# Re-timing of the dense-half expert choice, its softmax steps and the Scalar engine jobs beside them

A Trainium2 kernel in raw Bass, reviewed for correctness before it was run.

## The reference

~~~python
import math
import jax, jax.numpy as jnp
from jax import lax
import numpy as np
D_MODEL = 1024
BATCH = 1
SEQ = 512
DEPTH = 1
MIX_WIDTH = D_MODEL
SGU_WIDTH = MIX_WIDTH // 2
SGU_HEADS = 4
SGU_HEAD_DIM = SGU_WIDTH // SGU_HEADS
SGU_CHUNK = 128
RET_WIDTH = MIX_WIDTH - SGU_WIDTH
RET_HEADS = 4
RET_HEAD_DIM = RET_WIDTH // RET_HEADS
RET_CHUNK = 128
ROPE_BASE = 10000.0
IN_WIDTH = 2 * SGU_WIDTH + 4 * RET_WIDTH
IN_SPLITS = (SGU_WIDTH, 2 * SGU_WIDTH, 2 * SGU_WIDTH + RET_WIDTH,
             2 * SGU_WIDTH + 2 * RET_WIDTH, 2 * SGU_WIDTH + 3 * RET_WIDTH)
PEER_HEADS = 8
PEER_N_KEYS = 128
PEER_N_EXPERTS = PEER_N_KEYS * PEER_N_KEYS
PEER_TOPK = 16
PEER_QUERY_DIM = 256
PEER_KEY_DIM = PEER_QUERY_DIM // 2
PEER_TOKEN_BLOCK = 128
LN_EPS = 1e-5
GN_EPS = 1e-5
DEEPNORM_ALPHA = (2.0 * DEPTH) ** 0.25
DEEPNORM_BETA = (8.0 * DEPTH) ** -0.25
kernel_name = "hybrid_sgu_retention_peer_deepnorm"
def _layer_norm(x, w, b):
    xf = x.astype(jnp.float32)
    mu = xf.mean(-1, keepdims=True)
    var = jnp.square(xf - mu).mean(-1, keepdims=True)
    return ((xf - mu) * lax.rsqrt(var + LN_EPS) * w + b).astype(x.dtype)
def _rotary(x):
    s, dh = x.shape[1], x.shape[-1]
    half = dh // 2
    inv = ROPE_BASE ** (-jnp.arange(half, dtype=jnp.float32) / half)
    ang = jnp.arange(s, dtype=jnp.float32)[:, None] * inv[None, :]
    cos = jnp.cos(ang)[:, None, :]
    sin = jnp.sin(ang)[:, None, :]
    x1, x2 = x[..., :half], x[..., half:]
    return jnp.concatenate([x1 * cos - x2 * sin, x1 * sin + x2 * cos], -1).astype(x.dtype)
def _spatial_gating_group(u, v, ln_w, ln_b, w_s, b_s):
    u = jax.nn.gelu(u, approximate=False)
    v = _layer_norm(jax.nn.gelu(v, approximate=False), ln_w, ln_b)
    b, s, w = v.shape
    c = s // SGU_CHUNK
    vr = v.reshape(b, c, SGU_CHUNK, SGU_HEADS, SGU_HEAD_DIM)
    mixed = jnp.einsum('hlm,bcmhd->bclhd', w_s, vr) + b_s.T[None, None, :, :, None]
    return u * mixed.reshape(b, s, w).astype(u.dtype)
def _retention_one_direction(q, k, v, log_g, include_diag):
    b, h, s, dk = q.shape
    dv = v.shape[-1]
    L = RET_CHUNK
    c = s // L
    q = q.reshape(b, h, c, L, dk)
    k = k.reshape(b, h, c, L, dk)
    v = v.reshape(b, h, c, L, dv)
    pos = jnp.arange(L, dtype=jnp.float32)
    diff = pos[:, None] - pos[None, :]
    mask = (diff >= 0) if include_diag else (diff > 0)
    decay = jnp.where(mask[None], jnp.exp(jnp.maximum(diff, 0.0)[None] * log_g[:, None, None]), 0.0)
    scores = jnp.einsum('bhcld,bhcmd->bhclm', q, k) * decay[None, :, None]
    o_inner = jnp.einsum('bhclm,bhcmv->bhclv', scores, v)
    k_w = jnp.exp((L - 1 - pos)[None, :] * log_g[:, None])
    chunk_state = jnp.einsum('bhcld,bhclv->bhcdv', k * k_w[None, :, None, :, None], v)
    g_chunk = jnp.exp(L * log_g)[:, None, None]
    def step(state, s_c):
        return g_chunk * state + s_c, state
    _, prev = lax.scan(step, jnp.zeros_like(chunk_state[:, :, 0]), jnp.moveaxis(chunk_state, 2, 0))
    prev = jnp.moveaxis(prev, 0, 2)
    q_w = jnp.exp((pos + 1.0)[None, :] * log_g[:, None])
    o_cross = jnp.einsum('bhcld,bhcdv->bhclv', q * q_w[None, :, None, :, None], prev)
    return (o_inner + o_cross).reshape(b, h, s, dv)
def _retention_group(q, k, v, g, decay_fwd, decay_bwd, gn_w):
    b, s, _ = q.shape
    out_dtype = q.dtype
    q = _rotary(q.reshape(b, s, RET_HEADS, RET_HEAD_DIM))
    k = _rotary(k.reshape(b, s, RET_HEADS, RET_HEAD_DIM)) * (RET_HEAD_DIM ** -0.5)
    v = v.reshape(b, s, RET_HEADS, RET_HEAD_DIM)
    q, k, v = (t.transpose(0, 2, 1, 3) for t in (q, k, v))
    lg_f = jax.nn.log_sigmoid(decay_fwd.astype(jnp.float32))
    lg_b = jax.nn.log_sigmoid(decay_bwd.astype(jnp.float32))
    o_f = _retention_one_direction(q, k, v, lg_f, True)
    flip = lambda t: jnp.flip(t, axis=2)
    o_b = flip(_retention_one_direction(flip(q), flip(k), flip(v), lg_b, False))
    o = (o_f + o_b).transpose(0, 2, 1, 3).astype(jnp.float32)
    mu = o.mean(-1, keepdims=True)
    var = jnp.square(o - mu).mean(-1, keepdims=True)
    on = ((o - mu) * lax.rsqrt(var + GN_EPS)).reshape(b, s, RET_WIDTH) * gn_w
    return (jax.nn.silu(g.astype(jnp.float32)) * on).astype(out_dtype)
def _peer(h, w_q, sub_keys, u_tab, v_tab):
    b, s, d = h.shape
    q = (h @ w_q).reshape(b, s, PEER_HEADS, 2, PEER_KEY_DIM)
    scores = jnp.einsum('bshpd,hpnd->bshpn', q, sub_keys)
    top_s, top_i = lax.top_k(scores, PEER_TOPK)
    cand_s = top_s[..., 0, :, None] + top_s[..., 1, None, :]
    cand_i = top_i[..., 0, :, None] * PEER_N_KEYS + top_i[..., 1, None, :]
    cand_s = cand_s.reshape(b, s, PEER_HEADS, PEER_TOPK * PEER_TOPK)
    cand_i = cand_i.reshape(b, s, PEER_HEADS, PEER_TOPK * PEER_TOPK)
    best_s, best_pos = lax.top_k(cand_s, PEER_TOPK)
    expert_idx = jnp.take_along_axis(cand_i, best_pos, axis=-1)
    gates = jax.nn.softmax(best_s.astype(jnp.float32), axis=-1)
    n_blocks = (b * s) // PEER_TOKEN_BLOCK
    n_sel = PEER_HEADS * PEER_TOPK
    xb = h.reshape(n_blocks, PEER_TOKEN_BLOCK, d)
    ib = expert_idx.reshape(n_blocks, PEER_TOKEN_BLOCK, n_sel)
    gb = gates.reshape(n_blocks, PEER_TOKEN_BLOCK, n_sel).astype(h.dtype)
    def block(args):
        xt, it, gt = args
        act = jax.nn.gelu(jnp.einsum('td,ted->te', xt, u_tab[it]), approximate=False)
        return jnp.einsum('te,ted->td', gt * act, v_tab[it])
    out = lax.map(block, (xb, ib, gb))
    return out.reshape(b, s, d)
def setup_inputs(seed: int = 0) -> dict:
    key = jax.random.key(seed)
    ks = jax.random.split(key, 20)
    f32 = jnp.float32
    nrm = lambda k, shape, scale: jax.random.normal(k, shape, f32) * scale
    base_decay = jnp.asarray(np.log(2.0 ** (5.0 + np.arange(RET_HEADS)) - 1.0), f32)
    return {
        "x": jax.random.normal(ks[0], (BATCH, SEQ, D_MODEL), f32),
        "w_in": nrm(ks[1], (DEPTH, D_MODEL, IN_WIDTH), D_MODEL ** -0.5),
        "sgu_ln_w": 1.0 + nrm(ks[2], (DEPTH, SGU_WIDTH), 0.02),
        "sgu_ln_b": nrm(ks[3], (DEPTH, SGU_WIDTH), 0.02),
        "sgu_w_s": nrm(ks[4], (DEPTH, SGU_HEADS, SGU_CHUNK, SGU_CHUNK), SGU_CHUNK ** -0.5),
        "sgu_b": 1.0 + nrm(ks[5], (DEPTH, SGU_HEADS, SGU_CHUNK), 0.02),
        "ret_decay_fwd": base_decay[None] + nrm(ks[6], (DEPTH, RET_HEADS), 0.05),
        "ret_decay_bwd": base_decay[None] + nrm(ks[7], (DEPTH, RET_HEADS), 0.05),
        "ret_gn_w": 1.0 + nrm(ks[8], (DEPTH, RET_WIDTH), 0.02),
        "w_out": nrm(ks[9], (DEPTH, MIX_WIDTH, D_MODEL), DEEPNORM_BETA * MIX_WIDTH ** -0.5),
        "ln1_w": 1.0 + nrm(ks[10], (DEPTH, D_MODEL), 0.02),
        "ln1_b": nrm(ks[11], (DEPTH, D_MODEL), 0.02),
        "peer_w_q": nrm(ks[12], (DEPTH, D_MODEL, PEER_HEADS * PEER_QUERY_DIM), D_MODEL ** -0.5),
        "peer_sub_keys": nrm(ks[13], (DEPTH, PEER_HEADS, 2, PEER_N_KEYS, PEER_KEY_DIM), PEER_KEY_DIM ** -0.5),
        "peer_u": nrm(ks[14], (DEPTH, PEER_N_EXPERTS, D_MODEL), D_MODEL ** -0.5),
        "peer_v": nrm(ks[15], (DEPTH, PEER_N_EXPERTS, D_MODEL), DEEPNORM_BETA),
        "ln2_w": 1.0 + nrm(ks[16], (DEPTH, D_MODEL), 0.02),
        "ln2_b": nrm(ks[17], (DEPTH, D_MODEL), 0.02),
    }
def reference(x, w_in, sgu_ln_w, sgu_ln_b, sgu_w_s, sgu_b, ret_decay_fwd, ret_decay_bwd, ret_gn_w,
              w_out, ln1_w, ln1_b, peer_w_q, peer_sub_keys, peer_u, peer_v, ln2_w, ln2_b):
    for l in range(DEPTH):
        proj = x @ w_in[l]
        a_u, a_v, r_q, r_k, r_v, r_g = jnp.split(proj, IN_SPLITS, axis=-1)
        a_out = _spatial_gating_group(a_u, a_v, sgu_ln_w[l], sgu_ln_b[l], sgu_w_s[l], sgu_b[l])
        r_out = _retention_group(r_q, r_k, r_v, r_g, ret_decay_fwd[l], ret_decay_bwd[l], ret_gn_w[l])
        mixed = jnp.concatenate([a_out, r_out], axis=-1) @ w_out[l]
        h = _layer_norm(DEEPNORM_ALPHA * x + mixed, ln1_w[l], ln1_b[l])
        ffn = _peer(h, peer_w_q[l], peer_sub_keys[l], peer_u[l], peer_v[l])
        x = _layer_norm(DEEPNORM_ALPHA * h + ffn, ln2_w[l], ln2_b[l])
    return x
_drawn_inputs = setup_inputs
def setup_inputs(seed=0):
    import zlib
    import numpy as np
    out = dict(_drawn_inputs(seed))
    spreads = {}
    factors = {'sgu_ln_w': 3.209,
     'sgu_ln_b': 3.275,
     'sgu_b': 3.139,
     'ret_gn_w': 3.358,
     'ln2_w': 2.855,
     'ln2_b': 2.874}
    for name, (base, spread) in spreads.items():
        noise = np.random.default_rng([zlib.crc32(name.encode()), seed]).standard_normal(out[name].shape)
        drawn = base * np.exp(spread * noise) if base else spread * noise
        out[name] = __import__('jax').numpy.asarray(drawn.astype(out[name].dtype))
    for name, factor in factors.items():
        out[name] = (out[name] * factor).astype(out[name].dtype)
    return out
~~~

## The kernel before

This version passed the check below.

Parts that the change does not touch are left out, as marked.

~~~python
import numpy as np
import concourse.bass as bass
from concourse import mybir
from contextlib import ExitStack
P = 128
SEQ, D = 512, 1024
NT = SEQ // P
KC = D // P
GW = 512
HEADS = 4
PH, TOPK, NK = 8, 16, 128
RING = 6
TILE0 = 4
GATHERED = 2
GUNITS = GATHERED * PH
DENSE = (NT - GATHERED) * P
HALF = NK // 2
DRING = 8
FILL = list(range(16, HALF)) + list(range(16))
ROWS = GUNITS * TOPK
GROUPS = DENSE // 8
LAG = 2 * TOPK
ROUND_ROW = (70, 190)
PER_ROW = 32
def chosen_before(n):
    units = []
    if n == 0:
        units.append(1)
    if n % TOPK == 2 and n // TOPK + 2 < GUNITS:
        units.append(n // TOPK + 2)
    if n % 4 == 0 and n // 4 < DENSE // P * PH:
        units.append(GUNITS + n // 4)
    return units
BATCH = 4
HEAD_ORDER = list(range(TILE0, PH)) + list(range(TILE0))
ALPHA = 2.0 ** 0.25
EPS = 1e-5
SCALE = float(P) ** -0.5
STRIP = 2 * SEQ - P
NEG = -3.0e38
GV, GU, GQ, GK, GRV, GG = range(6)
GROUP_COL = {GV: 512, GU: 0, GQ: 1024, GK: 1536, GRV: 2048, GG: 2560}
WRING = 4
WPART = 4
def static_jobs():
    jobs = []
    def add(kind, *arg, by):
        jobs.append((kind, arg, by))
    def split(g, *parts):
        for c in parts:
            jobs.append(("split", (g, c), None))
    def transposed(t):
        add("xT", t, 0, by="dve")
        add("xT", t, 1, by="dve")
    transposed(0)
    split(GV, 0)
    transposed(1)
    split(GV, 1, 2, 3)
    for t in range(NT):
        add("gv", t, by="act")
        if t + 2 < NT:
            transposed(t + 2)
        if t in (1, 2):
            split(GU, 2 * (t - 1), 2 * (t - 1) + 1)
    add("wsT", by="act")
    for q in range(4):
        add("keysT", q, by="dve")
    for c in range(4):
        add("gu", c, by="act")
        if c < 2:
            split(GQ, 2 * c, 2 * c + 1)
    for h in range(HEADS):
        add("mix", h, by="dve")
    for i in range(2 * NT):
        w, t = divmod(i, NT)
        add("qk", w, t, by="dve")
        if i:
            add("qkT", *divmod(i - 1, NT), by="act")
        if t in (1, 2):
            split(GK + w, 2 * t - 2, 2 * t - 1)
    for t in range(NT):
        add("rv", t, by="act")
        if t == 0:
            add("qkT", 1, NT - 1, by="act")
        if t < 2:
            split(GG, 2 * t, 2 * t + 1)
    def score(h):
        for m in range(NT):
            add("score", h, m, by="dve")
    score(0)
    add("rg", 0, by="act")
    score(1)
    add("rg", 1, by="act")
    add("read", 0, by="dve")
    add("rg", 2, by="act")
    add("rg", 3, by="act")
    score(2)
    add("read", 1, by="dve")
    score(3)
    jobs.append(("norm", (1,), None))
    add("read", 2, by="dve")
    add("read", 3, by="dve")
    jobs.append(("norm", (3,), None))
    add("outA", 0, 0, by="dve")
    add("outA", 0, 1, by="dve")
    for h in range(HEADS):
        add("rT", h, by="act")
    front = len(jobs)
    for kind, *arg in (("out", 0, 0), ("out", 0, 1), ("outA", 1, 0), ("hT", 0, 0), ("hT", 0, 1),
                       ("query0", 0), ("keys0", 0), ("query0", 1), ("keys0", 1), ("outA", 1, 1),
                       ("out", 1, 0), ("out", 1, 1), ("out", 2, 0), ("out", 2, 1), ("query0", 2), ("keys0", 2),
                       ("out", 3, 0), ("out", 3, 1), ("query0", 3), ("keys0", 3),
                       ("hT", 1, 0), ("hT", 1, 1), ("hT", 2, 0), ("hT", 2, 1), ("hT", 3, 0), ("hT", 3, 1)):
        add(kind, *arg, by="dve" if kind in ("out", "outA") else "act")
    for t in range(GATHERED):
        jobs.append(("scale", (t,), None))
    for n in range(PH):
        add("query", n, 0, by="act")
        if n:
            add("keys", n - 1, 0, by="act")
        add("query", n, 1, by="act")
        if n:
            add("keys", n - 1, 1, by="act")
    add("keys", PH - 1, 0, by="act")
    add("keys", PH - 1, 1, by="act")
    during = {(0, 2): 0, (0, 9): 1, (0, 19): 2, (0, 28): 3, (1, 0): 7, (1, 8): 8, (1, 17): 9}
    within = {}
    for r in range(2):
        for n in range(HALF // 2):
            add("act", r, n, by="act")
            if (r, n) in during:
                jobs.append(("gelu", (during[r, n],), None))
            if (r, n) == (0, 29):
                jobs.append(("gates", (), None))
        if r == 0:
            add("selT", 0, by="act")
            add("selT", 1, by="act")
        for n in range(GROUPS):
            add("gate", r, n, by="dve")
            if (r, n) in within:
                jobs.append(("gelu", (within[r, n],), None))
        for u in range(4, 7) if r == 0 else range(10, GUNITS):
            jobs.append(("gelu", (u,), None))
        for n in range(HALF):
            jobs.append(("expert", (r, n), None))
    placed, used, n_front, n_score, n_late = [], [0] * 8, 0, 0, 0
    scoring = late = False
    for i, (kind, arg, by) in enumerate(jobs):
        if kind in ("split", "norm", "scale", "gelu", "gates", "expert"):
            placed.append((kind, arg, by, None, None))
            continue
        if kind == "out" and arg[0] < 2:
            b, n = next((b, n) for k, a, _, b, n in placed if k == "outA" and a == arg)
            placed.append((kind, arg, by, b, n))
            continue
        scoring = scoring or kind == "score"
        b = n_front % 8
        n_front += 1
        late = late or kind == "outA"
        if kind == "outA":
            b = 2 * arg[0] + arg[1]
        elif kind == "read":
            b = 4 + arg[0]
        elif scoring and not late:
            b = n_score % 4
            n_score += 1
        elif late:
            b = 4 + n_late % 4
            n_late += 1
        placed.append((kind, arg, by, b, used[b]))
        used[b] += 1
    return placed, used, front
def layer(nc, x, w_in, sgu_ln_w, sgu_ln_b, sgu_w_s, sgu_b, decay_fwd, decay_bwd, gn_w, w_out, ln1_w, ln1_b,
          w_q, sub_keys, peer_u, peer_v, ln2_w, ln2_b, rope, u_blocks, out):
    f32, i32 = mybir.dt.float32, mybir.dt.int32
    u32 = mybir.dt.uint32
    f32r = mybir.dt.float32r
    bf16 = mybir.dt.bfloat16
    ALU, ACT = mybir.AluOpType, mybir.ActivationFunctionType
    AX = mybir.AxisListType
    JOBS, USED, FRONT = static_jobs()
    BANK = {(kind,) + arg: (b, n) for kind, arg, _, b, n in JOBS}
    ctx = ExitStack()
    with ctx:
        def sb(name, shape, dt=f32):
            return ctx.enter_context(nc.sbuf_tensor(name, shape, dt))
        def sem(name):
            return ctx.enter_context(nc.semaphore(name))
        def parts(name, shape):
            with nc.sbuf_tensor(name, shape, f32r) as view:
                return view
        wparts = parts("weight_parts", [P, WRING * KC * GW])[:, :].rearrange("p (s k n) -> p s k n", s=WRING, k=KC)
        big = sb("big", [P, 16 * D])
        wring = big[:, :].rearrange("p (s k n) -> p s k n", s=WRING, k=KC)
        rows = big[:, :].rearrange("p (s n) -> p s n", n=D)
        urow = [rows[:, s, :] for s in range(RING)]
        vrow = [rows[:, 8 + s, :] for s in range(RING)]
        xlo = parts("x_lo", [P, NT * D])[:, :].rearrange("p (t k n) -> p t k n", t=NT, k=KC)
        xh = sb("xh", [P, NT * D])
        xhi = parts("x_hi", [P, KC * SEQ])[:, :].rearrange("p (k n) -> p k n", k=KC)
        xT = sb("xT", [P, KC, SEQ])
        def w_lo(g):
            return wparts[:, 2 * (g % 2), :, :]
        def w_hi(g):
            return wparts[:, 2 * (g % 2) + 1, :, :]
        def w_full(g):
            return wring[:, 2 * (g % 2), :, :]
        prob1 = big[:, 0:2048].rearrange("p (m n) -> p m n", m=NT)
        rnorm = big[:, 2048:4096].rearrange("p (h n) -> p h n", h=HEADS)
        y = sb("y", [P, NT * D])
        strip = y[:, 0:HEADS * STRIP].rearrange("p (h n) -> p h n", h=HEADS)
        pool_mem = sb("pool_mem", [P, 20480])
        S = pool_mem[:, 0:8192]
        mix1 = pool_mem[:, 8192:12288]
        qk1 = pool_mem[:, 12288:16384]
        lnp = pool_mem[:, 16384:18432].rearrange("p (a n) -> p a n", a=2)
        keysT = pool_mem[:, 18432:20480].rearrange("p (q n) -> p q n", q=2 * PH)
        X = pool_mem[:, 4096:20480].rearrange("p (i n) -> p i n", i=HALF)
        lnp2 = S[:, 0:2048].rearrange("p (a n) -> p a n", a=2)
        S4 = S.rearrange("p (t q n) -> p t q n", t=NT, q=2 * PH)
        rv = S[:, 0:2048].rearrange("p (t n) -> p t n", t=NT)
        gate = S[:, 2048:4096].rearrange("p (t n) -> p t n", t=NT)
        keys_raw = S[:, 2048:4096].rearrange("p (q n) -> p q n", q=2 * PH)
        gains = S[:, 4096:6144].rearrange("p (g n) -> p g n", g=4)
        prob0 = S[:, 6144:8192].rearrange("p (m n) -> p m n", m=NT)
        ws_raw = S[:, 6144:6656].rearrange("p (h n) -> p h n", h=HEADS)
        tmp = S[:, 6144:8192].rearrange("p (m n) -> p m n", m=NT)
        prob = [prob0, prob1]
        mixT = mix1.rearrange("p (k n) -> p k n", k=KC)
        vln = mixT[:, 4:8, :]
        ahead, behind = (mix1[:, 2048 + 1024 * i:2048 + 1024 * i + STRIP] for i in range(2))
        acc_rows = [y[:, t * D:(t + 1) * D] for t in range(GATHERED)]
        qh0 = y[:, 2 * D:2 * D + 512].rearrange("p (s q n) -> p s q n", s=2, q=2)
        qh = mix1[:, D:3 * D].rearrange("p (s q n) -> p s q n", s=2, q=2)
        qkT = qk1.rearrange("p (a h n) -> p a h n", a=2, h=HEADS)
        wq = qk1.rearrange("p (s k n) -> p s k n", s=2, k=KC)
        wr = sb("wr", [P, 1024])
        wsT = wr[:, 0:512].rearrange("p (h n) -> p h n", h=HEADS)
        ropet = wr[:, 512:1024].rearrange("p (t a n) -> p t a n", t=NT, a=2)
        xT1 = xT[:, :, :].rearrange("p k n -> p (k n)")
        hT = xT1.rearrange("p (a k n) -> p a k n", a=2, k=KC)
        dring = [wr[:, :], y[:, 2048:3072], xT1[:, 0:1024], xT1[:, 1024:2048]] + [rows[:, s, :] for s in (6, 7, 14, 15)]
        ohj = y[:, 3072:4096].bitcast(bf16).rearrange("p (b q n t) -> p b q n t", b=2, q=2, t=4)
        lookd = y[:, 3072:4096].bitcast(bf16)
        ohi = sb("ohi", [P, 2, 3, HALF, 4], bf16)
        grid = sb("grid", [P, NK, 4], bf16)
        table = sb("table", [P, TOPK, TOPK], bf16)
        work = sb("work", [P, 512])
        lookg = work[:, 0:256].bitcast(bf16)
        eqi = work[:, 256:512].bitcast(bf16).rearrange("p (q n t) -> p q n t", q=2, t=4)
        ident = sb("ident", [P, P])
        iota = sb("iota", [P, NK])
        dec = sb("dec", [P, 10, 2 * HEADS])
        st = sb("st", [P, 8, 6])
        mv = sb("mv", [P, 8, 2])
        nw = sb("nw", [P, 4, 8])
        top = sb("top", [P, 2, TOPK])
        topi = sb("topi", [P, BATCH + 1, 2, TOPK], u32)
        pos = sb("pos", [P, TOPK], u32)
        posab = sb("posab", [P, BATCH + 1, 2, TOPK], u32)
        topb = sb("topb", [P, BATCH, 2, TOPK], bf16)
        posb = sb("posb", [P, BATCH, 2, TOPK], bf16)
        pick = sb("pick", [P, 2, TOPK])
        best = sb("best", [P, GUNITS, TOPK])
        idx = sb("idx", [P, GUNITS, TOPK], i32)
        negmax = sb("negmax", [P, GUNITS])
        esum = sb("esum", [P, GUNITS])
        rsum = sb("rsum", [P, GUNITS])
        dots = sb("dots", [P, 4, TOPK])
        wgt = sb("wgt", [P, 2, TOPK])
        sel = sb("sel", [P, 2, 2, PH, TOPK])
        gated = sb("gated", [P, 2 * PH, TOPK])
        dsum = sb("dsum", [P, 2 * PH])
        selT = sb("selT", [P, 2, DENSE], bf16)
        pieces = sb("pieces", [P, DENSE // 4, 3, 4], bf16)
        gateT = [work[:, 256:512], work[:, 0:256]]
        ps = ctx.enter_context(nc.psum_tensor("ps", [P, 8, 512], f32))
# ... lines 278 to 329 left out
        def _(sp):
# ... lines 331 to 370 left out
            def load_block(b):
# ... lines 372 to 374 left out
                elif b == 2:
                    sp.wait_ge(s_wqd, TILE0 + PH)
                elif b >= DRING:
                    sp.wait_ge(s_blkd, b - DRING + 1)
# ... lines 379 to 384 left out
            for b in range(2 * HALF):
                load_block(b)
            sp.wait_ge(s_best, PH)
            sp.dma_start(lnp2[:, 0, :], ln2_w[0].partition_broadcast(P)).then_inc(s_ln, 16)
            sp.dma_start(lnp2[:, 1, :], ln2_b[0].partition_broadcast(P)).then_inc(s_ln, 16)
# ... lines 390 to 447 left out
        def _(act):
            A = nc.scalar
# ... lines 450 to 457 left out
            for kind, arg, by, b, n in JOBS:
# ... lines 459 to 473 left out
                if kind == "split":
# ... lines 475 to 478 left out
                    continue
                if by != "act" and kind != "xT":
                    continue
                act.wait_ge(full[b], n + 1)
# ... lines 483 to 539 left out
                elif kind == "act":
                    r, n_ = arg
                    i = FILL[2 * n_] if r == 0 else 2 * n_
                    if i == 0 and r == 0:
                        act.wait_ge(s_chosen, 2 * PH)
                    if i == 48 and r == 0:
                        act.wait_ge(s_h, 2 * NT)
                    A.activation(X[:, i:i + 2, :], bank.rearrange("p (i n) -> p i n", i=2), ACT.Gelu
# ... lines 548 to 561 left out
        def _(dve):
            V = nc.vector
# ... lines 564 to 589 left out
            def layer_norm(z, w, b, done=None, known=0):
# ... lines 591 to 597 left out
                for i in range(n):
# ... lines 599 to 601 left out
                    last = V.scalar_tensor_tensor(z[:, c], z[:, c], r, b[:, c], ALU.mult, ALU.add)
                    if done is not None and i < n - 1:
                        last.then_inc(done, 1)
                return last
# ... lines 606 to 640 left out
            for kind, arg, by, b, n in JOBS[:FRONT]:
                if kind == "wsT":
# ... lines 643 to 647 left out
                    for t in range(NT):
                        dve.wait_ge(s_gv, t + 1)
                        layer_norm(vln[:, t, :], gains[:, 0, :], gains[:, 1, :]).then_inc(s_vln, 1)
                if kind == "rv" and arg[0] == 0:
                    decay_strips()
                if kind == "split" and arg[0] == GV:
                    dve.wait_ge(s_whi, arg[1] + 1)
                    w_low(V, *arg).then_inc(s_gvlo, 1)
# ... lines 656 to 691 left out
                elif kind == "qk":
                    w, t = arg
                    if w == 0 and t == 0:
                        dve.wait_ge(s_rope, 16)
                    x1 = bank4[:, :, 0:64]
# ... lines 697 to 771 left out
                fence()
                V.tensor_tensor(e, e, tb.unsqueeze(3).broadcast_to([P, n, TOPK, TOPK]), ALU.mult)
                for width in (8, 4, 2):
                    fence()
                    V.tensor_tensor(e[:, :, 0:width, :], e[:, :, 0:width, :], e[:, :, width:2 * width, :], ALU.add)
                fence()
                for s in range(n // 2):
                    V.tensor_tensor(chosen(s), e[:, 2 * s:2 * s + 2, 0, :], e[:, 2 * s:2 * s + 2, 1, :], ALU.add)
                fence()
            def choose_gathered(u):
                t, h = divmod(u, PH)
                if t == 0 and h < TILE0:
                    dve.wait_ge(s_sc0, h + 1)
                elif t == 0:
                    dve.wait_ge(s_sc, 2 * (h - TILE0) + 2)
                else:
                    dve.wait_ge(s_sc, 2 * PH)
                choose(S4[:, t, 2 * h:2 * h + 2, :], best[:, u, :], BATCH)
                look_up(slice(BATCH, BATCH + 1), lookg, lambda s: pick[:])
                V.scalar_tensor_tensor(idx[:, u, :], pick[:, 0, :], float(NK), pick[:, 1, :],
                                       ALU.mult, ALU.add).then_inc(s_idx, 1)
                V.tensor_scalar(negmax[:, u:u + 1], best[:, u, 0:1], -1.0, None, ALU.mult).then_inc(s_best, 1)
            def choose_dense(n):
                i, a = divmod(n, 2)
                h = HEAD_ORDER[i]
                dve.wait_ge(s_sc, 2 * i + 2)
                choose(S4[:, GATHERED + a, 2 * h:2 * h + 2, :], gated[:, a * PH + h, :], n % BATCH)
                fence().then_inc(s_chosen, 1)
                if n % BATCH == BATCH - 1:
                    look_up(slice(0, BATCH), lookd,
                            lambda s: sel[:, s % 2, :, HEAD_ORDER[(n - BATCH + 1 + s) // 2], :])
            def dense_offsets():
                V.tensor_copy(dsum[:], gated[:, :, 0])
                fence()
                V.tensor_tensor(gated[:], gated[:], dsum[:].unsqueeze(2).broadcast_to([P, 2 * PH, TOPK]),
                                ALU.subtract).then_inc(s_off, 1)
            def dense_gates():
                dve.wait_ge(s_dexp, 1)
                V.tensor_reduce(dsum[:], gated[:], AX.X, ALU.add)
                fence()
                V.reciprocal(dsum[:], dsum[:])
                fence()
                V.tensor_tensor(gated[:], gated[:], dsum[:].unsqueeze(2).broadcast_to([P, 2 * PH, TOPK]),
                                ALU.mult).then_inc(s_gates, 1)
            def product_row(n):
                u, e = divmod(n, TOPK)
                dve.wait_ge(s_u[n % RING], 16 * (1 + n // RING))
                V.tensor_tensor_reduce(out=urow[n % RING], in0=urow[n % RING],
                                       in1=xh[:, u // PH * D:(u // PH + 1) * D], scale=1.0, scalar=0.0,
                                       op0=ALU.mult, op1=ALU.add, accum_out=dots[:, u % 4, e:e + 1]).then_inc(s_dot, 1)
            def weights(u):
                dve.wait_ge(s_exp, u + 1)
                V.reciprocal(rsum[:, u:u + 1], esum[:, u:u + 1])
                fence()
                dve.wait_ge(s_gel, u + 1)
                V.scalar_tensor_tensor(wgt[:, u % 2, :], dots[:, u % 4, :], rsum[:, u:u + 1], best[:, u, :],
                                       ALU.mult, ALU.mult)
                fence()
            def add_row(n):
                u, e = divmod(n, TOPK)
                t = u // PH
                if n == 0:
                    dve.wait_ge(s_y, GATHERED)
                if e == 0:
                    weights(u)
                dve.wait_ge(s_v[n % RING], 16 * (1 + n // RING))
                V.scalar_tensor_tensor(acc_rows[t], vrow[n % RING], wgt[:, u % 2, e:e + 1], acc_rows[t],
                                       ALU.mult, ALU.add).then_inc(s_vadd, 1)
                fence()
            def gate_rows(r, n):
                g = r * GROUPS + n
                t0 = 8 * n
                def spread(row, width):
                    return selT[:, row, t0:t0 + 8].rearrange("p (q t) -> p q t", q=2).unsqueeze(2).broadcast_to(
                        [P, 2, width, 4])
                def both(part, width):
                    return part.unsqueeze(1).broadcast_to([P, 2, width, 4])
                V.tensor_tensor(eqi, spread(0, HALF), both(grid[:, r * HALF:(r + 1) * HALF, :], HALF), ALU.is_equal)
                V.tensor_tensor(ohj[:, g % 2], spread(1, NK), both(grid[:], NK), ALU.is_equal)
                fence()
                if g:
                    b, used_ = BANK["gate", (g - 1) // GROUPS, (g - 1) % GROUPS]
                    dve.wait_ge(full[b], used_ + 1)
                V.tensor_tensor(ohi[:].rearrange("p q c n t -> p q c (n t)"),
                                eqi.rearrange("p q n t -> p q (n t)").unsqueeze(2).broadcast_to([P, 2, 3, HALF * 4]),
                                pieces[:, 2 * n:2 * n + 2].rearrange("p q c t -> p (q c) t").unsqueeze(2).broadcast_to(
                                    [P, 6, HALF, 4]), ALU.mult)
                fence().then_inc(s_oh, 1)
            def gate_pieces():
                for c in range(3):
                    piece = pieces[:, :, c, :]
                    whole, rest = (gateT[k % 2].rearrange("p (g t) -> p g t", t=4) for k in (c, c + 1))
                    V.tensor_copy(piece, whole)
                    if c < 2:
                        fence()
                        V.tensor_tensor(rest, whole, piece, ALU.subtract)
                    fence()
            def dense_weights(r, n):
                b, used_ = BANK["gate", r, n]
                dve.wait_ge(full[b], used_ + 1)
                if n == 0:
                    dve.wait_ge(s_act, r + 1)
                x3 = X[:, :, 8 * n:8 * n + 8]
                V.tensor_tensor(x3, ps[:, b, :].rearrange("p (t i) -> p i t", t=8), x3, ALU.mult).then_inc(free[b], 1)
            def finish(z):
                return layer_norm(z, lnp2[:, 0, :], lnp2[:, 1, :], s_ln2)
            V.tensor_copy(grid[:], iota[:].unsqueeze(2).broadcast_to([P, NK, 4]))
            V.tensor_copy(table[:], iota[:, 0:TOPK].unsqueeze(2).broadcast_to([P, TOPK, TOPK]))
            dve.wait_ge(s_ln, 32)
            residual(0, 0)
            fence()
            V.bn_stats(st[:, 0, :], xh[:, 0:512])
            residual(0, 1)
            first_norm(0, known=1)
            residual(1, 0)
            residual(1, 1)
            first_norm(1)
            choose_gathered(0)
            residual(2, 0)
            residual(2, 1)
            first_norm(2)
            residual(3, 0)
            residual(3, 1)
            first_norm(3)
            for n in range(ROWS + LAG):
                for c in chosen_before(n) if n < ROWS else ():
                    if c < GUNITS:
                        choose_gathered(c)
                    else:
                        choose_dense(c - GUNITS)
                if n == 64:
                    dense_offsets()
                if n == 68:
                    dense_gates()
                for r in range(2):
                    if n == ROUND_ROW[0] and r == 0:
                        dve.wait_ge(s_selT, 2)
                        gate_pieces()
                    if 0 <= n - ROUND_ROW[r] < GROUPS // PER_ROW:
                        first = (n - ROUND_ROW[r]) * PER_ROW
                        for g in range(first, first + PER_ROW):
                            gate_rows(r, g)
                            if g:
                                dense_weights(r, g - 1)
                        if first + PER_ROW == GROUPS:
                            dense_weights(r, GROUPS - 1)
                            fence().then_inc(s_wgtd, 1)
                if n < ROWS:
                    product_row(n)
                if n >= LAG:
                    add_row(n - LAG)
                if n == PH * TOPK + LAG:
                    dve.wait_ge(s_ln, 64)
                    finish(acc_rows[0]).then_inc(s_ln2, 1)
                    fence()
            finish(acc_rows[1]).then_inc(s_ln2, 1)
            fence()
            dve.wait_ge(s_vdone, 1)
            for a in range(2):
                t = GATHERED + a
                z = xh[:, t * D:(t + 1) * D]
                for c in (0, 512):
                    V.scalar_tensor_tensor(z[:, c:c + 512], z[:, c:c + 512], ALPHA, acc[a][:, c:c + 512],
                                           ALU.mult, ALU.add)
                fence()
                finish(z).then_inc(s_ln2, 1)
                fence()
        @block.tensor
        def _(pe):
            T = nc.tensor
            def product(dst, lhs, rhs, n):
                for i in range(n):
                    last = T.matmul(dst, lhs(i), rhs(i), start=(i == 0), stop=(i == n - 1))
                return last
            def project(dst, g, first, x_of, w_of, x_left=True):
                xs, ws = (lambda k: x_of(xhi4, k), lambda k: x_of(xlo, k)), (w_hi(g), w_lo(g))
                for n, (xp, wp) in enumerate(((0, 0), (1, 0), (0, 1))):
                    for k in range(KC):
                        if first and k % (KC // WPART) == 0 and n != 1:
                            c = k * WPART // KC
                            if n == 0:
                                pe.wait_ge(s_whi, WPART * g + c + 1)
                            elif g == GV:
                                pe.wait_ge(s_gvlo, c + 1)
                            else:
                                pe.wait_ge(s_wlo, WPART * (g - 1) + c + 1)
                        a, b_ = xs[xp](k), w_of(ws[wp], k)
                        last = T.matmul(dst, *((a, b_) if x_left else (b_, a)),
                                        start=(n == 0 and k == 0), stop=(n == 2 and k == KC - 1))
                return last
            def project_tokens(dst, g, t):
                return project(dst, g, t == 0, lambda x_, k: x_[:, t, k, :], lambda w_, k: w_[:, k, :])
            def group(half):
                pe.wait_ge(s_wo[half], 16)
                return wring[:, 2 + half, :, :]
            xhi4 = xhi.rearrange("p k (t n) -> p t k n", t=NT)
            def block_of(r, n):
                b_ = 2 * HALF * r + n
                pe.wait_ge(s_blk[b_ % DRING], 16 * (1 + b_ // DRING))
                return dring[b_ % DRING]
            pe.wait_ge(s_const, 3)
            for kind, arg, by, b, n in JOBS:
                if kind in ("split", "norm", "scale", "gelu", "gates"):
                    continue
                if kind == "expert":
                    r, i = arg
                    if i == 0:
                        pe.wait_ge(s_wgtd, r + 1)
                    if i == 0 and r == 0:
                        for b in range(4):
                            pe.wait_ge(free[b], USED[b])
                    rows_v = block_of(r, HALF + i)
                    for a in range(2):
                        for half in range(2):
                            last = T.matmul(acc[a][:, half * 512:(half + 1) * 512], X[:, i, a * P:(a + 1) * P],
                                            rows_v[:, half * 512:(half + 1) * 512], start=(r == 0 and i == 0),
                                            stop=(r == 1 and i == HALF - 1))
                    last.then_inc(s_blkd, 1)
                    continue
                if n and not (kind == "out" and arg[0] < 2):
                    pe.wait_ge(free[b], n)
                bank = ps[:, b, :]
                bank4 = bank.rearrange("p (c n) -> p c n", c=4)
                used = None
                if kind == "xT":
                    t, half = arg
                    if half == 0:
                        pe.wait_ge(s_x[t], 16)
                    for i in range(4):
                        k = 4 * half + i
                        last = T.transpose(bank4[:, i, :], xh[:, t * D + k * P:t * D + (k + 1) * P], ident[:])
                elif kind == "gv":
                    t = arg[0]
                    pe.wait_ge(s_xT, 2 * t + 2)
                    last = project_tokens(bank, GV, t)
                    used = t == NT - 1
                elif kind == "wsT":
                    pe.wait_ge(s_ws, 16)
                    for h in range(HEADS):
                        last = T.transpose(bank4[:, h, :], ws_raw[:, h, :], ident[:])
                elif kind == "keysT":
                    if arg[0] == 0:
                        pe.wait_ge(s_keys, 16)
                    for i in range(4):
                        last = T.transpose(bank4[:, i, :], keys_raw[:, 4 * arg[0] + i, :], ident[:])
                elif kind == "gu":
                    c = arg[0]
                    last = project(bank, GU, c == 0, lambda x_, k: x_[:, :, k, :],
                                   lambda w_, k: w_[:, k, c * P:(c + 1) * P], x_left=False)
                    used = c == 3
                elif kind == "mix":
                    h = arg[0]
                    if h == 0:
                        pe.wait_ge(s_vln, NT)
                        pe.wait_ge(s_wsT, 1)
                    for c in range(NT):
                        last = T.matmul(bank4[:, c, :], vln[:, c, h * P:(h + 1) * P], wsT[:, h, :],
                                        start=True, stop=True)
                elif kind == "qk":
                    w_, t = arg
                    last = project_tokens(bank, GQ + w_, t)
                    used = t == NT - 1
                elif kind == "qkT":
# ... lines 1035 to 1042 left out
                elif kind == "score":
                    h, m = arg
                    if h == 0 and m == 0:
                        pe.wait_ge(s_qkT, 2 * NT)
                    last = T.matmul(bank, qkT[:, 1, h, m * P:(m + 1) * P], qkT[:, 0, h, :], start=True, stop=True)
# ... lines 1048 to 1060 left out
                elif kind == "outA":
# ... lines 1062 to 1066 left out
                    continue
                elif kind == "out" and arg[0] < 2:
                    t, half = arg
                    pe.wait_ge(s_rT, HEADS)
# ... lines 1071 to 1084 left out
                elif kind == "query0":
                    h = arg[0]
                    pe.wait_ge(s_wq[h % 2], 16 * (h // 2 + 1))
                    for p in range(2):
                        for k in range(KC):
                            if h == 0 and p == 0 and k % 4 == 0:
                                pe.wait_ge(s_hT, k // 4 + 1)
                            last = T.matmul(bank4[:, p, :], wq[:, h % 2, k, p * P:(p + 1) * P], hT[:, 0, k, 0:P],
# ... lines 1093 to 1120 left out
                elif kind == "act":
                    r, n_ = arg
                    for q in range(2):
                        cols = block_of(r, 2 * n_ + q).rearrange("p (k n) -> p k n", k=KC)
                        last = product(bank[:, q * DENSE:(q + 1) * DENSE], lambda k: cols[:, k, :],
                                       lambda k: hT[:, 1, k, :], KC)
                        T.drain().then_inc(s_blkd, 1)
                elif kind == "selT":
# ... lines 1129 to 1131 left out
                    T.transpose(bank4[:, 1, :], sel[:, a, 1].rearrange("p h k -> p (h k)"), ident[:])
                    last = T.transpose(bank4[:, 2, :], gated[:, a * PH:(a + 1) * PH, :].rearrange("p h k -> p (h k)"),
                                       ident[:])
                elif kind == "gate":
# ... lines 1136 to 1143 left out
                last.then_inc(full[b], 1)
                if kind == "query0" or (kind == "query" and arg[1] == 1):
                    T.drain().then_inc(s_wqd, 1)
                if used:
                    T.drain().then_inc(s_wdone, 1)
                if kind == "out" and arg == (NT - 1, 1):
                    T.drain().then_inc(s_wdone, 2)
                if kind == "score" and arg == (HEADS - 1, NT - 1):
                    T.drain().then_inc(s_scored, 1)
            T.drain().then_inc(s_vdone, 1)
_INS = ["x", "w_in", "sgu_ln_w", "sgu_ln_b", "sgu_w_s", "sgu_b", "ret_decay_fwd", "ret_decay_bwd", "ret_gn_w",
        "w_out", "ln1_w", "ln1_b", "peer_w_q", "peer_sub_keys", "peer_u", "peer_v", "ln2_w", "ln2_b"]
def kernel(**inputs):
# ... lines 1157 to 1162 left out
    for name in _INS:
        a = _np.ascontiguousarray(inputs[name])
        arrays[f"in_{name}_dram"] = a
        args.append(nc.dram_tensor(f"in_{name}_dram", a.shape, _mybir.dt.from_np(a.dtype), kind="ExternalInput").ap())
# ... lines 1167 to 1172 left out
    args.append(nc.dram_tensor("rope_dram", table.shape, _mybir.dt.float32, kind="ExternalInput").ap())
    blocks = _np.ascontiguousarray(inputs["peer_u"][0].reshape(NK, NK, KC, P).transpose(0, 3, 2, 1))
    arrays["u_blocks_dram"] = blocks
    args.append(nc.dram_tensor("u_blocks_dram", blocks.shape, _mybir.dt.float32, kind="ExternalInput").ap())
    out = nc.dram_tensor("out_dram", (1, SEQ, D), _mybir.dt.float32, kind="ExternalOutput").ap()
# ... lines 1178 to 1181 left out
~~~

## The change

The change packs the sixteen dense top-k choices into gathered rows 8 to 53, one every third row, instead of one every fourth row from row 0. The subtraction of the maximum and the gate normalisation then move up to rows 58 and 62. On the Scalar engine the exponential moves to follow block pair 28, and two of the gathered GELU jobs move slightly later. The aim is for the transposed selections and gates to be ready before the dense round at row 70, so that the Vector engine waits less.

~~~diff
--- before.py
+++ after.py
@@ -27,10 +27,10 @@
     if n == 0:
         units.append(1)
     if n % TOPK == 2 and n // TOPK + 2 < GUNITS:
         units.append(n // TOPK + 2)
-    if n % 4 == 0 and n // 4 < DENSE // P * PH:
-        units.append(GUNITS + n // 4)
+    if n >= 8 and (n - 8) % 3 == 0 and (n - 8) // 3 < DENSE // P * PH:
+        units.append(GUNITS + (n - 8) // 3)
     return units
 BATCH = 4
 HEAD_ORDER = list(range(TILE0, PH)) + list(range(TILE0))
 ALPHA = 2.0 ** 0.25
@@ -122,16 +122,16 @@
         if n:
             add("keys", n - 1, 1, by="act")
     add("keys", PH - 1, 0, by="act")
     add("keys", PH - 1, 1, by="act")
-    during = {(0, 2): 0, (0, 9): 1, (0, 19): 2, (0, 28): 3, (1, 0): 7, (1, 8): 8, (1, 17): 9}
+    during = {(0, 2): 0, (0, 9): 1, (0, 20): 2, (0, 30): 3, (1, 0): 7, (1, 8): 8, (1, 17): 9}
     within = {}
     for r in range(2):
         for n in range(HALF // 2):
             add("act", r, n, by="act")
             if (r, n) in during:
                 jobs.append(("gelu", (during[r, n],), None))
-            if (r, n) == (0, 29):
+            if (r, n) == (0, 28):
                 jobs.append(("gates", (), None))
         if r == 0:
             add("selT", 0, by="act")
             add("selT", 1, by="act")
@@ -898,11 +898,11 @@
                     if c < GUNITS:
                         choose_gathered(c)
                     else:
                         choose_dense(c - GUNITS)
-                if n == 64:
+                if n == 58:
                     dense_offsets()
-                if n == 68:
+                if n == 62:
                     dense_gates()
                 for r in range(2):
                     if n == ROUND_ROW[0] and r == 0:
                         dve.wait_ge(s_selT, 2)
~~~

## The check

The check is the build for the chip, then a run in the instruction-level simulator with its race detector on. The run must end, and the outputs must be finite and agree with the reference within bounds. The ways it can end:

A. it passes
B. a data race: two accesses to the same memory (SBUF, PSUM or DRAM) that nothing orders, a PSUM bank conflict among them
C. a semaphore race: a wait that different increments can meet, or an increment or clear that is not ordered with a wait and can change what the wait sees
D. deadlock or hang: instructions wait on each other for ever, whether the build finds the cycle, the simulator stops, or the run times out
E. NaN or inf turns up in an output or on the way
F. wrong values: finite, but they differ from the reference by more than the check allows
G. a read of memory that was never written or still holds another tile's data, or an access out of bounds
H. the build refuses the kernel: no space, an operand or instruction that the hardware rules do not allow, or a check of the builder such as low-precision accumulation
I. the chip stops the program with an error

## The review, before the run

**Counts.** `(n - 8) // 3 < DENSE // P * PH` gives units 0 to 15 at n = 8, 11, …, 53, each once. Batches of four end at n = 17, 29, 41 and 53, so `look_up` still runs four times. `s_chosen` reaches 16 at n = 53. All of `gated` and `sel` is written before n = 58. Safe.

**Shared row.** At n = 50 `choose_gathered(5)` is followed directly by `choose_dense(14)`. The old code had the same pair at n = 0. Gathered units use slot `BATCH` and dense ones slots 0 to 3, and old batches already had gathered choices inside them. Safe.

**Deadlock, Scalar against Vector.**
- `act` (0,24) is where `FILL` returns to 0. It waits for `s_chosen` 16, so for row 53. Up to there the Vector engine needs only `weights(0)` and `weights(1)` (rows 32 and 48), whose GELUs follow pairs 2 and 9.
- `gates` after pair 28 needs `s_off` from row 58. The Vector engine waits for `s_dexp` at row 62.
- `gelu(3)` needs the dots of rows 48 to 63. It now follows pair 30, behind `gates`. Left at pair 28 it would have preceded `gates` and closed a cycle with row 62, so that move is needed and right.
- `weights(2)` at row 64 needs `gelu(2)` after pair 20. `weights(3)` at row 80 needs pair 30. Both are met.
- Row 70 waits for `s_selT` 2, which needs pair 31 and `s_gates`. No cycle.

**PSUM banks.** `gelu` and `gates` take no bank in `static_jobs`, so every bank number and use count stays the same. Safe.

**Aliases.** `X[:, 0:16]` lies over `S4` tiles 2 and 3 and is still guarded by `s_chosen`. `lookd` shares bytes with `ohj`, which is first written at row 70, after row 53. `dots[:, u % 4]` keeps its distances. Safe.

**Least trusted place: `work`.** `gateT = [work[:, 256:512], work[:, 0:256]]`. `gate_pieces` starts from `gateT[0]`, so the Scalar engine's `selT` job must fill it from the transposed `gated`. The rest of `work` is Vector scratch: `lookg` is its lower half, and `choose` very probably uses it for replaced scores and the 256 candidates.

The Scalar write is ordered behind the Vector engine through `s_gates`, which the PE presumably awaits before the `selT` transposes. The last gathered choice before the round is `choose_gathered(6)`, at n = 66 (66 % 16 == 2).

- Before, `dense_gates` ran at row 68. The choice at row 66 preceded `s_gates`, and no other choice came before the row 70 wait on `s_selT`.
- Now `dense_gates` runs at row 62. `choose_gathered(6)` comes after `s_gates` and before the `s_selT` wait.

Nothing visible orders the row 66 choice against the Scalar copy into `work[:, 256:512]`. The latest Vector point that the Scalar queue is seen to await is `gelu(3)`, so row 63. The next Vector wait on the Scalar engine's `selT` is at row 70.

If `choose` touches the upper half, the two engines write the same bytes unordered. Gates could also be overwritten by candidates, but the race detector reports first. The body of `choose` is not shown. A 512-column `work` fits 2 × 128 replaced scores plus 256 candidates exactly. If `choose` replaces scores in place and keeps its candidates in the lower half, the change is safe. The reversed order of `gateT`, which keeps the Scalar write clear of `lookg`, hints that way.

**Numerics.** The same operations run on the same operands. `gated` goes through subtract, exp, sum and multiply in the same order.

Chances: A 0.38, B 0.54, C 0.01, D 0.03, E 0.005, F 0.02, G 0.005, H 0.005, I 0.005.

Forecast: B

## The result

The version failed with a data race.

~~~text
RaceCondition: Single-core race (core 0)
WRITE(work) without proper synchronization with prior op READ(work) which is DVE instruction #1003, but this WRITE is only synchronized with DVE instructions through #989.
Prior Instruction I-5084 : DVE MaxIndex out=[dt.uint32@topi_set+136:[[160, 128], [1, 8]]] in=[dt.float32@top_set+8:[[32, 128], [1, 8]], dt.float32@work_set+256:[[512, 128], [1, 128]]] 
Current Instruction I-3165 : ACT Activation out=[dt.float32@work_set+256:[[512, 128], [1, 128]]] in=[dt.float32@ps_set+2304:[[4096, 128], [1, 128]], 0, 1, 0] func=ActivationFunctionType.Copy  update:S[bank_free4]++1
~~~

## The repair

A later version passed the same check. Against the failing version:

~~~diff
--- before.py
+++ after.py
@@ -895,19 +895,19 @@
             first_norm(3)
             for n in range(ROWS + LAG):
                 for c in chosen_before(n) if n < ROWS else ():
                     if c < GUNITS:
                         choose_gathered(c)
                     else:
                         choose_dense(c - GUNITS)
                 if n == 58:
                     dense_offsets()
-                if n == 62:
+                if n == 67:
                     dense_gates()
                 for r in range(2):
                     if n == ROUND_ROW[0] and r == 0:
                         dve.wait_ge(s_selT, 2)
                         gate_pieces()
                     if 0 <= n - ROUND_ROW[r] < GROUPS // PER_ROW:
                         first = (n - ROUND_ROW[r]) * PER_ROW
                         for g in range(first, first + PER_ROW):
                             gate_rows(r, g)
~~~

## Why

**The two accesses.** The tool names a Scalar write and an earlier Vector read of the same 128 columns of `work`, from column 256.

The write is a Copy from `ps_set+2304`. With 512 columns per bank, 2304 = 4 × 512 + 256, so it is bank 4, `bank4[:, 2, :]`. There the `selT` job puts the transposed `gated`. The bank count agrees: 4 `rT` jobs, 20 late front jobs, 32 query and key jobs and 32 `act` jobs come before `("selT", 0)`. That is 88, and 88 % 4 = 0 gives bank 4. The destination is the first half of `gateT[0]`, that is `work[:, 256:384]`.

The read is a MaxIndex that writes `topi_set+136`. `topi` has 32 columns per slot, and 136 = 4 × 32 + 8, so the slot is 4, which is `BATCH`. Only `choose_gathered` passes `BATCH` to `choose`. A gathered choice therefore keeps scores in the upper half of `work`.

**Which choice.** Gathered choices come before row 0, at row 0, and at rows with `n % TOPK == 2`: 2, 18, 34, 50, 66, 82 and on. Row 50 precedes `dense_gates` at row 62 in the Vector program. Row 82 follows `dve.wait_ge(s_selT, 2)` at row 70. Only `choose_gathered(6)` at row 66 lies between the two.

**How the order was lost.** The Vector engine signals that the gates are ready with `ALU.mult).then_inc(s_gates, 1)` at the end of `dense_gates`. The transposes of `gated` and the Copy depend on those gates; the lines that wait on `s_gates` are left out. Before the change `dense_gates` ran at row 68, after the row 66 choice, so the signal also covered that choice's use of `work`. The change to `if n == 62:` puts the signal four rows ahead of it. Nothing then holds the Copy back until the choice has finished. The tool says the write is ordered only through Vector instruction #989, while the read is #1003.

**The repair.** Its only edit is `if n == 62:` to `if n == 67:`. The choice of row 66 now precedes `dense_gates` in the Vector engine's program, so `s_gates` again stands for the end of its use of `work`. The next choice, at row 82, is still behind the row 70 wait. This is a real ordering and not a silenced check, though it rests on row numbers and not on a semaphore for `work`.

The repair closes no wait cycle. The exponential needs `s_off` from row 58. `gelu(2)`, wanted at row 64, stands after pair 20, ahead of `gates` after pair 28. The row 70 wait still follows row 67.

The rest of the change survives in the passing version: the three-row spacing of dense choices, `dense_offsets` at row 58, and the moved `gelu` and `gates` jobs. None of it caused this fault.

**Not settled.** The body of `choose`, the `selT` copy and the waits of the Scalar jobs are left out. The evidence does not show whether #989 is the last instruction of `dense_gates` or a later one that a Scalar job awaits, such as a dot product for `gelu(3)`. Nor does it show which values a run without the detector would give.

## On a chip

It could do harm on a chip: the Copy could replace scores that the row 66 choice is still searching, or the choice's scratch writes could replace gates before `gate_pieces` reads them at row 70, giving wrong experts or weights without an error. The architecture overview in the Trainium skill says that engines run in parallel and that unsynchronised access to the same memory is a real hazard. Whether the two would overlap in time on a chip was not run.

## The review in hindsight

The forecast was right and named the exact place. The deciding step was to list the gathered choices by row and compare them with the moved signal: "`choose_gathered(6)` comes after `s_gates` and before the `s_selT` wait." It rightly set this against the old order, where row 66 preceded row 68.

What remained open was whether `choose` uses the upper half of `work`. The review judged this from size, "2 × 128 replaced scores plus 256 candidates exactly", and the MaxIndex read of 128 columns at column 256 bears that out for one set of scores. It also gave some weight to "The reversed order of `gateT`", which it took as a hint of safety; that pointed the wrong way.

The deadlock analysis fits the printed code, and no run contradicts it: `gelu(3)` had to move behind `gates` for the row 62 version. "The latest Vector point that the Scalar queue is seen to await is `gelu(3)`" says slightly too much, since the Scalar wait for that job is among the lines left out.

## What to carry to other kernels

When a signal is moved earlier in one engine's program, list every instruction that it now precedes, not only the data it was named for. A semaphore that announces one result may also be the only thing that hands over a shared scratch buffer. For each buffer with several views, such as `work` here, find the other engine's accesses that the signal releases and the wait that puts this engine behind them again, and check that the move has not put a use between the signal and that wait.
